# A change to a kernel

A Trainium2 kernel in Tile. Each change is traced through the code before it is run; then its result is given, and at the end why.

## The inputs

From the reference program:

~~~python
D_MODEL = 1024
BATCH = 1
SEQ = 1024
DEPTH = 1
HEAD_DIM = 64
A_Q_HEADS = 8
A_KV_HEADS = 2
A_WIDTH = A_Q_HEADS * HEAD_DIM
A_KV_WIDTH = A_KV_HEADS * HEAD_DIM
WINDOW = 128
BLOCK = 128
B_WIDTH = 256
B_BLOCKS = 4
B_BLOCK_DIM = B_WIDTH // B_BLOCKS
CONV_WIDTH = 4
LRU_C = 8.0
C_HEADS = 4
C_WIDTH = C_HEADS * HEAD_DIM
DECAY_RANK = 32
AICL_RANK = 32
VRES_RANK = 16
C_SHIFT_WIDTH = 3 * C_WIDTH + DECAY_RANK + AICL_RANK
GN_EPS = 64e-5
D_MIX = A_WIDTH + B_WIDTH + C_WIDTH
SPLIT_SIZES = (A_WIDTH, A_KV_WIDTH, A_KV_WIDTH, A_WIDTH,
               B_WIDTH, B_WIDTH,
               C_SHIFT_WIDTH, C_WIDTH)
D_IN = sum(SPLIT_SIZES)
LN_EPS = 1e-5
ALPHA = (2 * DEPTH) ** 0.25
BETA = (8 * DEPTH) ** -0.25
_first_inputs = first_inputs
_narrow_inputs = first_inputs
DEPTH_2 = 2
N_A = DEPTH_2 // 2
N_B = DEPTH_2 - N_A
N_META = 16
POOL_WINDOWS = (2, 4, 8, 16)
N_POOL_GROUPS = len(POOL_WINDOWS)
POOL_GROUP_DIM = D_MODEL // N_POOL_GROUPS
N_HEADS = 8
QK_NOPE_DIM = 128
def setup_inputs(seed=0):
    out = dict(first_inputs(seed))
    for name, value in second_inputs(seed + 1).items():
        if name != "x":
            out[name + "_2"] = value
    return out
def setup_inputs(seed=0):
    import zlib
    import numpy as np
    out = dict(_drawn_inputs(seed))
    spreads = {}
    factors = {'attn_sinks': 3.326,
     'meta_tokens_2': 3.48,
     'a_norm_2': 3.158,
     'a_scale_2': 3.119,
     'b_norm_2': 8.0,
     'b_q_norm_2': 8.0,
     'kv_norm_2': 8.0,
     'kv_lat_norm_2': 8.0,
     'router_g_bias_2': 22.047,
     'router_e_bias_2': 6.861}
    for name, (base, spread) in spreads.items():
        noise = np.random.default_rng([zlib.crc32(name.encode()), seed]).standard_normal(out[name].shape)
        drawn = base * np.exp(spread * noise) if base else spread * noise
        out[name] = __import__('jax').numpy.asarray(drawn.astype(out[name].dtype))
    for name, factor in factors.items():
        out[name] = (out[name] * factor).astype(out[name].dtype)
    return out
~~~

## The kernel

This version passes the check below. Parts that the changes do not touch are left out, as marked.

~~~python
import itertools
import numpy as np
from contextlib import ExitStack
import concourse.bacc as bacc
import concourse.bass as bass
import concourse.tile as tile
from concourse import mybir
from concourse._compat import with_exitstack
from concourse.bass_utils import run_bass_kernel_spmd
F32 = mybir.dt.float32
F32R = mybir.dt.float32r
BF16 = mybir.dt.bfloat16
# ... lines 13 to 18 left out
D = 1024
# ... lines 20 to 22 left out
NT = 9
NE = 32
FE = 256
# ... lines 26 to 74 left out
def moe_rows(lay):
    return (L, 0) if lay == 0 else (S, NMETA)
class Ctx:
    pass
def setup(K, ctx, cst):
    nc, tc = K.nc, K.tc
    K.const = ctx.enter_context(tc.tile_pool(name="const", bufs=1))
    K.small = K.moec = K.work = K.wring = None
    K.dram = ctx.enter_context(tc.tile_pool(name="dram", bufs=1, space=DRAM))
    K.ident = K.const.tile([128, 128], F32, name="ident")
# ... lines 85 to 87 left out
    K.vec = {}
    o = 0
    for name, n in VECTORS:
        K.vec[name] = vec[:, o:o + n]
# ... lines 92 to 99 left out
    K.upper_b = K.const.tile([128, 128], BF16, name="upper_b")
    nc.vector.tensor_copy(K.upper_b, K.upper)
    K.ones_b = K.const.tile([128, 128], BF16, name="ones_b")
    nc.vector.memset(K.ones_b, 1.0)
    K.mhalf = K.const.tile([128, 1], F32, name="mhalf")
    nc.vector.memset(K.mhalf, -0.5)
    K.rank8 = K.const.tile([128, 8], F32, name="rank8")
    nc.vector.tensor_scalar(K.rank8, K.iota[:, 0:8], -1.0, 8.0, op0=ALU.mult, op1=ALU.add)
    K.rank4 = K.rank8[:, 4:8]
    K.hn_d = [K.dram.tile([moe_rows(l)[0], D], F32, name=f"hn_d{l}") for l in range(2)]
    K.y_d = [K.dram.tile([2 * moe_rows(l)[0], D], F32, name=f"y_d{l}") for l in range(2)]
# ... lines 111 to 152 left out
class Weave:
    def __init__(w):
        w.t, w.streams, w.n = 0.0, [], 0
    def add(w, prio, gen, wait=0.0):
        w.n += 1
        w.streams.append([prio, w.n, w.t + wait, gen])
        w.streams.sort(key=lambda x: x[:2])
    def run(w, until):
        while not until():
            late = []
            for s in list(w.streams):
                if s[2] > w.t + 1e-6:
                    late.append(s[2])
# ... lines 166 to 178 left out
class First:
    def __init__(f, K, cst):
        f.K = K
# ... lines 182 to 212 left out
    def load_x(f):
        nc, K = f.nc, f.K
# ... lines 215 to 217 left out
        for i in range(8):
            x = f.io.tile([128, D], F32, name="x_in", tag="x_in", bufs=4)
# ... lines 220 to 277 left out
    def c_items(f, B):
# ... lines 279 to 289 left out
        for n, c0, m0 in ((2, 256, 2), (3, 0, 0), (4, 512, 4)):
            for q in range(2):
                def put(xs, n=n, q=q):
                    nc.scalar.dma_start(f.d_in[n, q * 128:(q + 1) * 128, :], xs)
                items.append(([(C_C + c0 + q * 128, 128)], lambda q=q, m0=m0, put=put: f.shifted(B, m0 + q, 128, put), None))
        return items
    def low_rank(f, B, x3):
# ... lines 297 to 303 left out
        for i in range(2):
            for q in range(2):
                o = B.tile([128, S], F32, name="wo", tag="xs", bufs=2)
# ... lines 307 to 318 left out
    def prep(f, P, u):
        nc, K, v = f.nc, f.K, f.v
# ... lines 321 to 331 left out
        sg, a, k, r, vv = l3[:, 0], l3[:, 1], l3[:, 2], l2[:, 0], l2[:, 1]
# ... lines 333 to 357 left out
        for q in range(2):
            nc.vector.tensor_tensor_scan(Ls[:, q, :], f.cst["scanm"], sg[:, q, :], 0.0, ALU.mult, ALU.add)
        e = P.tile(W, F32, name="p_e", tag="p_w", bufs=3)
        gt(sg, Ls, sg, op=ALU.subtract)
        nc.scalar.activation(e, sg, AF.Exp, scale=-HC)
# ... lines 363 to 404 left out
    def chain_init(f, R):
        nc = f.nc
        f.bk = []
        for b in range(2):
# ... lines 409 to 413 left out
            f.bk.append((bk, ar, zb))
# ... lines 415 to 443 left out
    def chain(f, R):
        nc, K, v = f.nc, f.K, f.v
# ... lines 446 to 488 left out
        for i in range(NCH):
# ... lines 490 to 540 left out
            if c == 3:
                f.W.add(1, f.chain_out(R, g, loads.pop(g)))
# ... lines 543 to 546 left out
        nc, K, v = f.nc, f.K, f.v
# ... lines 548 to 577 left out
    def gate(f, cols, m):
# ... lines 579 to 586 left out
    def lru_item(f, P, q):
        nc = f.nc
        def make():
            xb = P.tile([128, S + 3], F32, name="xb", tag="xb", bufs=1)
            nc.gpsimd.memset(xb[:, 0:3], 0.0)
            def sink(h, ps):
                nc.scalar.activation(xb[:, 3 + h * 512:515 + h * 512], ps, AF.Copy)
                if h:
                    f.xb.append(xb)
            return sink
        return [(C_XB + q * 128, 128)], make, lambda h: f.conv == 2 * q
    def lru(f, P):
        nc, K, v = f.nc, f.K, f.v
# ... lines 600 to 602 left out
        for q in range(2):
# ... lines 604 to 607 left out
            for h in range(2):
# ... lines 609 to 618 left out
                for g in range(2):
# ... lines 620 to 623 left out
                    th.append(t)
# ... lines 625 to 641 left out
        nc, K = f.nc, f.K
# ... lines 643 to 680 left out
    def swa(f, P):
        nc, K, v = f.nc, f.K, f.v
# ... lines 683 to 736 left out
        for b in range(33):
            if b < 32:
# ... lines 739 to 745 left out
                yield 0.43, max(0.0, at.get(b - 1, 0.0) - W.t - 0.43) if b else 4.7
# ... lines 747 to 753 left out
    def proj(f, tiles):
# ... lines 755 to 758 left out
        wo = f.A["w_out"][0]
        for j in range(8):
            tag = ("wraw", "whi", "wlo")[j % 3]
            raw = f.wp.tile([128, D], F32, name="woraw", tag=tag, bufs=1 if j % 3 == 0 else 2)
            if j < 4:
                nc.sync.dma_start(raw[0:64], wo[j * 64:j * 64 + 64, :])
                nc.sync.dma_start(raw[64:128], wo[256 + j * 64:256 + j * 64 + 64, :])
            else:
                nc.sync.dma_start(raw, wo[j * 128:(j + 1) * 128, :])
# ... lines 768 to 789 left out
    def out_proj(f, P, started):
        nc, K, A = f.nc, f.K, f.A
        two = lambda: [P.tile([128, 8, 128], F32R, name=n, tag=n, bufs=2) for n in ("yhi", "ylo")]
        ys = two()
        g = P.tile([128, 2, D], F32, name="lng", bufs=1)
        nc.scalar.dma_start(g[:, 0, :], A["ln_g"][0][None, :].to_broadcast([128, D]))
        nc.scalar.dma_start(g[:, 1, :], A["ln_b"][0][None, :].to_broadcast([128, D]))
# ... lines 797 to 815 left out
    def run(f, hold, ctx, started):
        nc, tc, K = f.nc, f.tc, f.K
# ... lines 818 to 823 left out
        with ExitStack() as st:
# ... lines 825 to 831 left out
            gb, gc = ([f.gate([(c + q * 128, 128)], m + q) for q in range(2)] for c, m in ((C_GB, 4), (C_GC, 6)))
            ga = [f.gate([(C_GA + m * 64, 64), (C_GA + 256 + m * 64, 64)], m) for m in range(4)]
# ... lines 834 to 866 left out
def first_max(K, v, n, rank, out, tag):
    nc = K.nc
    m = K.small.tile([128, NT, 1], F32, name="fm", tag=tag + "m", bufs=1)
    nc.vector.tensor_reduce(m, v, AX.X, ALU.max)
    eq = K.small.tile([128, NT, n], F32, name="fe", tag=tag + "e", bufs=1)
    nc.vector.tensor_tensor(eq, v, m.to_broadcast([128, NT, n]), op=ALU.is_equal)
    nc.vector.tensor_tensor(eq, eq, rank[:, None, :].to_broadcast([128, NT, n]), op=ALU.mult)
    k = K.small.tile([128, NT, 1], F32, name="fk", tag=tag + "k", bufs=1)
# ... lines 875 to 877 left out
def moe_consts(K, lay, P):
# ... lines 879 to 886 left out
    g = P.tile([128, D], F32, name="fg", bufs=1)
    nc.scalar.dma_start(g, A["ffn_norm_2"][lay][None, :].to_broadcast([128, D]))
# ... lines 889 to 891 left out
def moe_front(K, lay, P, i, x, C):
    nc = K.nc
    wr, rb, g, lg = C
    r = rows_of(i)
    t0 = tok0(i) - moe_rows(lay)[1]
# ... lines 897 to 902 left out
    rs = rstd(K, P, x[:r], r, D, "m")
# ... lines 904 to 908 left out
    hn = P.tile([128, D], F32, name="hn", tag="hn", bufs=K.hbufs)
# ... lines 910 to 914 left out
def moe_route(K, lay, lg):
    nc = K.nc
    sm, mc = K.small, K.moec
# ... lines 918 to 928 left out
    stt(sel2, oh[:, 0], -3e38, sel, op0=ALU.mult, op1=ALU.add)
    m2 = first_max(K, sel2, 8, K.rank8, oh[:, 1], "b")
    gb = goh[:, :, :, None].to_broadcast([128, NT, 4, 8])
    top2 = T("top2", [NT, 8])
    tt(top2, oh[:, 0], oh[:, 1], op=ALU.add)
    both = T("both", [NT, 32], dt=BF16)
    tt(both.rearrange("p t (g e) -> p t g e", g=4), gb, top2[:, :, None, :].to_broadcast([128, NT, 4, 8]), op=ALU.mult)
    pp = K.ps_a.tile([128, 512], F32, name="pp", tag="acc")
    nc.tensor.matmul(pp[:, 0:NT * 32], lhsT=K.upper_b, rhs=both.rearrange("p t e -> p (t e)"), start=True, stop=False)
    for k in range(1, NT):
        nc.tensor.matmul(pp[:, k * 32:NT * 32], lhsT=K.ones_b, rhs=both[:, 0:NT - k, :].rearrange("p t e -> p (t e)"),
                         start=False, stop=k == NT - 1)
    pc = K.ps_a.tile([128, 512], F32, name="pc", tag="acc")
    for k in range(NT):
        nc.tensor.matmul(pc[:, 0:32], lhsT=K.ones_b, rhs=both[:, k, :], start=k == 0, stop=k == NT - 1)
    eo = T("eo", [2, NT, 32], K.tabs, BF16)
    rhs = T("srhs", [2, NT, 3, 32], K.tabs, BF16)
    for j in (1, 0):
        (gt if j else tt)(eo[:, j].rearrange("p t (g e) -> p t g e", g=4), gb,
                          oh[:, j][:, :, None, :].to_broadcast([128, NT, 4, 8]), op=ALU.mult)
        for a in range(2):
            row = K.tok1[:, (2 * lay + a) * NT:(2 * lay + a + 1) * NT]
            gt(rhs[:, j, :, a, :], eo[:, j], row[:, :, None].to_broadcast([128, NT, 32]), op=ALU.mult)
    nc.scalar.activation(rhs[:, 1, :, 2, :], eo[:, 1], AF.Copy)
    pos = T("pos", [2, NT], K.tabs)
    for j in (1, 0):
        t = T("pt", [NT, 32])
        tt(t, pp[:, 0:NT * 32].rearrange("p (t e) -> p t e", e=32), eo[:, j], op=ALU.mult)
        nc.vector.tensor_reduce(pos[:, j, :, None], t, AX.X, ALU.add)
    cnt, cnti = T("cnt", [1], K.tabs), T("cnti", [1], K.tabs, I32)
    R = dict(pos=pos, rhs=rhs, cnt=cnti)
    R["tab"] = slot_table(K, lay, R, pos, K.tabs)
    nc.vector.tensor_reduce(cnt, pc[:, 0:32], AX.X, ALU.max)
    nc.vector.tensor_copy(cnti, cnt)
    e4, s4, d, den = T("e4", [NT, 4]), T("s4", [NT, 1]), T("gd", [NT, 1]), T("gden", [NT, 1])
    gate = R["gate"] = mc.tile([128, NT, 2], F32, name="gate")
    tt(e4, lg[:, :, 0:4], gm.to_broadcast([128, NT, 4]), op=ALU.subtract)
    nc.scalar.activation(e4, e4, AF.Exp)
    nc.vector.tensor_reduce(s4, e4, AX.X, ALU.add)
    tt(d, m2, m1, op=ALU.subtract)
    nc.scalar.activation(d, d, AF.Exp)
    stt(den, d, 1.0, s4, op0=ALU.add, op1=ALU.mult)
    nc.vector.reciprocal(gate[:, :, 0:1], den)
    tt(gate[:, :, 1:2], gate[:, :, 0:1], d, op=ALU.mult)
    return R
def slot_table(K, lay, R, pos, P):
    nc = K.nc
    ps = K.ps_a.tile([128, 512], F32, name="pst", tag="acc")
    for j in (1, 0):
        n = 32 * (2 + j)
        for i0, i1 in ((0, 5), (5, NT)):
            sh = [128, i1 - i0, 128]
            oh = K.small.tile([128, 5, 128], BF16, name="poh", tag="poh", bufs=2)
            nc.vector.tensor_tensor(oh[:, 0:i1 - i0], K.iota[:, None, :].to_broadcast(sh), pos[:, j, i0:i1, None].to_broadcast(sh),
                                    op=ALU.is_equal)
            for i in range(i0, i1):
                nc.tensor.matmul(ps[:, 0:n], lhsT=oh[:, i - i0], rhs=R["rhs"][:, j, i].rearrange("p a e -> p (a e)")[:, 0:n],
                                 start=j == 1 and i == 0, stop=j == 0 and i == NT - 1)
    row, z = (K.small.tile([128, 32], F32, name=n, tag=n, bufs=1) for n in ("trow", "tz"))
    lo = K.small.tile([128, 32], F32, name="tlo", tag="tlo", bufs=1)
    nc.vector.tensor_copy(lo, ps[:, 0:32])
    nc.vector.scalar_tensor_tensor(row, ps[:, 32:64], 16.0, lo, op0=ALU.mult, op1=ALU.add)
    nc.vector.tensor_scalar(z, row, 0.0, BIG, op0=ALU.is_equal, op1=ALU.mult)
    nc.vector.scalar_tensor_tensor(row, row, -1.0, z, op0=ALU.add, op1=ALU.add)
    tab = P.tile([128, 2, 32], I32, name="tab", bufs=1)
    nc.vector.tensor_copy(tab[:, 0], row)
    nc.vector.scalar_tensor_tensor(tab[:, 1], ps[:, 64:96], float(moe_rows(lay)[0]), row, op0=ALU.mult, op1=ALU.add)
    return tab
def load_unit(K, lay, e, k, t):
    nc, A = K.nc, K.A
    one = isinstance(e, int)
    w = lambda n: A[n][lay, e] if one else A[n][lay][bass.ds(e, 1)]
    if k < 2:
        t = t.rearrange("p (q j f) -> p q j f", q=2, j=4)
        for q, n in enumerate(("w_gate_2", "w_up_2")):
            r = w(n).rearrange("(p j) f -> p j f" if one else "o (p j) f -> p (o j) f", j=8)
            nc.sync.dma_start(t[:, q], r[:, 4 * k:4 * k + 4, :])
    else:
        t = t.rearrange("p (j d) -> p j d", j=2)
        nc.sync.dma_start(t, w("w_down_2").rearrange("(j p) d -> p j d" if one else "o (j p) d -> p (o j) d", j=2))
    return t
class Weights:
    def __init__(w, K, lay, P, n):
        w.K, w.lay, w.P, w.n, w.k, w.units = K, lay, P, n, -1, []
    def tile(w):
        w.k = (w.k + 1) % w.n
        return w.P.tile([128, 2048], F32, name="wu", tag=f"wu{w.k}", bufs=1)
    def feed(w, n=1):
        for _ in range(n):
            u = len(w.units)
            if u < 3 * NE:
                w.units.append(load_unit(w.K, w.lay, u // 3, u % 3, w.tile()))
def halves(K, src):
    r = []
    for n in ("whi", "wlo"):
        t = K.work.tile([128, 1024], F32R, name=n, tag=n, bufs=4)
        r.append(t.rearrange("p (a b c) -> p a b c", a=src.shape[1], b=src.shape[2]))
    split(K.nc, src, r[0], r[1])
    return r
def gather(K, lay, src, xg):
    K.nc.gpsimd.indirect_dma_start(out=xg, out_offset=None, in_=K.hn_d[lay],
                                   in_offset=bass.IndirectOffsetOnAxis(ap=src, axis=0),
                                   bounds_check=moe_rows(lay)[0] - 1, oob_is_err=False)
    return xg
def expert(K, lay, get, done, xg, dst, y_d):
    nc = K.nc
    xT = [K.work.tile([128, 8, 128], F32R, name=n, tag=n, bufs=2) for n in ("xThi", "xTlo")]
    for a in range(2):
        tp = K.ps_t.tile([128, 4, 128], F32, name="tp", tag="tp")
        for j in range(4):
            nc.tensor.transpose(tp[:, j, :], xg[:, (4 * a + j) * 128:(4 * a + j + 1) * 128], K.ident)
        split(nc, tp, xT[0][:, 4 * a:4 * a + 4, :], xT[1][:, 4 * a:4 * a + 4, :])
    pg = K.ps_m.tile([128, 2, FE], F32, name="pg", tag="pg")
    for b in range(4):
        if b % 2 == 0:
            gu = get(b // 2)
        hi, lo = halves(K, gu[:, :, 2 * (b % 2):2 * (b % 2) + 2, :])
        if b % 2:
            done()
        for i in range(2):
            j = 2 * b + i
            mm3(nc, pg, (xT[0][:, j, :], xT[1][:, j, :]), (hi[:, :, i, :], lo[:, :, i, :]), start=j == 0, stop=j == 7)
    sg = K.work.tile([128, FE], F32, name="sg", tag="sg", bufs=2)
    nc.scalar.activation(sg, pg[:, 0, :], AF.Silu)
    hh = K.work.tile([128, FE], F32, name="hh", tag="hh", bufs=2)
    nc.vector.tensor_tensor(hh, sg, pg[:, 1, :], op=ALU.mult)
    th = K.ps_a.tile([128, 4, 128], F32, name="th", tag="acc")
    for j in range(2):
        nc.tensor.transpose(th[:, j, :], hh[:, j * 128:(j + 1) * 128], K.ident)
    hT = [K.work.tile([128, 2, 128], F32R, name=n, tag=n, bufs=2) for n in ("hhhi", "hhlo")]
    split(nc, th[:, 0:2, :], hT[0], hT[1])
    y = K.work.tile([128, D], F32, name="ye", tag="ye", bufs=2)
    py = K.ps_m.tile([128, 2, 512], F32, name="py", tag="py", bufs=1)
    wd = get(2)
    for j in range(2):
        hi, lo = halves(K, wd[:, j:j + 1, :].rearrange("p o (q d) -> p o q d", q=2))
        for q in range(2):
            mm3(nc, py[:, q], (hT[0][:, j, :], hT[1][:, j, :]), (hi[:, 0, q, :], lo[:, 0, q, :]), start=j == 0, stop=j == 1)
# ... lines 1067 to 1073 stand in the diff
RING = 9
MORE_AT = 3
def moe_experts(K, lay, lg, w):
    nc, tc = K.nc, K.tc
    pool = K.pool
    y_d = K.y_d[lay]
    with pool("mtab") as K.tabs:
        K.xg = []
        for b in range(2):
            t = K.tabs.tile([128, D], F32, name=f"xg{b}", bufs=1)
            nc.gpsimd.memset(t, 0.0)
            K.xg.append(t)
        with pool("mrt") as K.small:
            R = moe_route(K, lay, lg)
            tab = R["tab"]
        with pool("mexp") as K.work, tc.tile_pool(name="ps_m", bufs=2, space=PSUM, reuse_waits="tile") as K.ps_m:
            K.scat = []
            xg = [gather(K, lay, tab[:, 0, e:e + 1], K.xg[e]) for e in range(2)]
            for e in range(NE):
                if e == MORE_AT:
                    moe_more(K, lay, R, y_d)
                    K.scat = []
                expert(K, lay, lambda k: w.units[3 * e + k], w.feed, xg[e], tab[:, 1, e:e + 1], y_d)
                if e + 2 < NE:
                    xg.append(gather(K, lay, tab[:, 0, e + 2:e + 3], K.xg[e % 2]))
    return R["gate"]
def moe_add(K, lay, P, h, gate):
    nc = K.nc
    y_d = K.y_d[lay]
    n = moe_rows(lay)
    yv = y_d.rearrange("(j t) d -> t j d", j=2)
    ys = {}
    def load(i):
        r, t0 = rows_of(i), tok0(i) - n[1]
        ys[i] = P.tile([128, 2, D], F32, name="yc", tag="yc", bufs=K.ybufs)
        nc.sync.dma_start(ys[i][:r], yv[t0:t0 + r])
    for i in range(lay, min(NT, lay + K.ybufs)):
        load(i)
    for i in range(lay, NT):
        r = rows_of(i)
        y = ys.pop(i)
        for j in range(2):
            nc.vector.scalar_tensor_tensor(h[i][:r], y[:r, j], gate[:r, i, j:j + 1], h[i][:r], op0=ALU.mult, op1=ALU.add)
        if i + K.ybufs < NT:
            load(i + K.ybufs)
        yield i
def moe_more(K, lay, R, y_d):
    nc, tc = K.nc, K.tc
    n = nc.values_load(R["cnt"][0:1, 0:1], min_val=0, max_val=L)
    with tc.If(n > 128):
        nblk = (n + 127) // 128
        with K.pool("mov") as K.small:
            pos = K.small.tile([128, 2, NT], F32, name="pos2", bufs=1)
            nc.vector.tensor_copy(pos, R["pos"])
            with tc.For_i(1, nblk, 1) as b:
                nc.vector.tensor_scalar(pos, pos, -128.0, None, op0=ALU.add)
                tab = slot_table(K, lay, R, pos, K.small)
                with tc.For_i(0, NE, 1) as e:
                    K.scat = []
                    get = lambda k: load_unit(K, lay, e, k, K.small.tile([128, 2048], F32, name="wo", tag="wo", bufs=1))
                    xg = K.small.tile([128, D], F32, name="xgo", bufs=1)
                    nc.gpsimd.memset(xg, 0.0)
                    sd = K.small.tile([128, 2], I32, name="sd", bufs=1)
                    nc.vector.tensor_copy(sd[:, 0:1], tab[:, 0, bass.ds(e, 1)])
                    nc.vector.tensor_copy(sd[:, 1:2], tab[:, 1, bass.ds(e, 1)])
                    expert(K, lay, get, lambda: None, gather(K, lay, sd[:, 0:1], xg), sd[:, 1:2], y_d)
WIN = (2, 4, 8, 16)
ASCALE = float((128 + 64) ** -0.5)
def second_constants():
    f = np.float32
    p = np.arange(128)
    c = {}
    band = np.zeros((128, 4, 128), f)
    halo = np.zeros((128, 4, 16), f)
    band0 = np.zeros((16, 4, 16), f)
    halo0 = np.zeros((16, 4, 16), f)
    for g, w in enumerate(WIN):
        d = p[None, :] - p[:, None]
        band[:, g] = ((d >= 0) & (d < w)) / f(w) - (d == 0)
        d = p[None, :16] + 128 - p[:, None]
        halo[:, g] = (d < w) / f(w)
        halo0[:, g] = halo[112:, g]
        t = np.arange(16)
        d = t[None, :] - t[:, None]
        band0[:, g] = ((d >= 0) & (d < w)) / np.minimum(t + 1, w)[None, :].astype(f) - (d == 0)
    c["band"] = np.concatenate([band, halo], 2)
    z = np.zeros((16, 4, 32), f)
    z[:, :, :16], z[:, :, 16:] = band0, halo0
    c["band0"] = z
    pos = np.arange(L).astype(f)
    inv = (np.float64(10000.0) ** (-(np.arange(0, 64, 2) / 64.0))).astype(f)
    ang = pos[:, None] * inv[None, :]
    cs, sn = np.cos(ang).astype(f), np.sin(ang).astype(f)
    rope = np.zeros((128, NT, 2, 64), f)
    for i in range(NT):
        r = rows_of(i)
        t = slice(tok0(i), tok0(i) + r)
        rope[:r, i, 0] = np.concatenate([cs[t], cs[t]], 1)
        rope[:r, i, 1] = np.concatenate([-sn[t], sn[t]], 1)
    c["rope"] = rope
    c["ropeq"] = np.stack([np.concatenate([cs[NMETA:].T] * 4), np.concatenate([sn[NMETA:].T, -sn[NMETA:].T] * 2)], 1)
    c["maskc"] = np.where(p[None, :] > p[:, None], -1e30, 0.0).astype(f)
    return c
def rstd(K, P, src, rows, n, tag):
    nc = K.nc
    junk = P.tile([128, n], BF16, name="jk", tag="jk" + tag, bufs=1)
    ss = P.tile([128, 3], F32, name="ss", tag="ss" + tag, bufs=3)
    nc.scalar.activation(junk[:rows], src, AF.Square, accum_out=ss[:rows, 0:1])
    nc.vector.tensor_scalar(ss[:rows, 1:2], ss[:rows, 0:1], 1.0 / n, EPS, op0=ALU.mult, op1=ALU.add)
    nc.gpsimd.tensor_tensor(ss[:rows, 2:3], ss[:rows, 1:2], K.mhalf[:rows], op=ALU.pow)
    return ss[:rows, 2:3]
def bcast_row(K, P, src, name, n=D):
    t = P.tile([128, n], F32, name=name, bufs=1)
    K.nc.scalar.dma_start(t, src[None, :].to_broadcast([128, n]))
    return t
def load_const(K, P, cst, names):
    o = {}
    for n in names:
        t = P.tile(list(cst[n].shape), F32, name="c" + n, bufs=1)
        K.nc.scalar.dma_start(t, cst[n])
        o[n] = t
    return o
def pool_mixer(K, P, cst, h):
    nc, A = K.nc, K.A
    C = load_const(K, P, cst, ("band", "band0"))
    last = None
    hna = lambda n: P.tile([128, D], F32, name=n, tag="hna", bufs=3)
    sc = hna("asc")
    nc.scalar.dma_start(sc, A["a_scale_2"][0][None, :].to_broadcast([128, D]))
    w = [P.tile([128, 4, 2, 256], F32R, name=n, bufs=1) for n in ("awhi", "awlo")]
    for a in range(2):
        gs = slice(2 * a, 2 * a + 2)
        raw = hna("awraw").rearrange("p (g j d) -> p g j d", g=2, j=2)
        nc.sync.dma_start(raw, A["a_w_2"][0][gs].rearrange("g (j p) d -> p g j d", p=128))
        s2 = sc.rearrange("p (g d) -> p g d", g=4)[:, gs, None, :].to_broadcast([128, 2, 2, 256])
        nc.vector.tensor_tensor(raw, raw, s2, op=ALU.mult)
        gn = K.vec["a_norm_2"][:, 4 * a:4 * a + 4].rearrange("p (g j) -> p g j", g=2)
        nc.vector.tensor_tensor(raw, raw, gn[:, :, :, None].to_broadcast([128, 2, 2, 256]), op=ALU.mult)
        split(nc, raw, w[0][:, gs], w[1][:, gs])
    for i in range(NT):
        r = rows_of(i)
        rs = rstd(K, P, h[i][:r], r, D, "a")
        t = hna("hna")
        nc.vector.tensor_scalar(t[:r], h[i][:r], rs, None, op0=ALU.mult)
        pp = [P.tile([128, 8, 128], F32R, name=n, tag=n, bufs=2) for n in ("pphi", "pplo")]
        halo = P.tile([128, 8, 16], F32, name="halo", tag="halo", bufs=2)
        band = C["band0"] if i == 0 else C["band"]
# ... lines 1221 to 1241 left out
class Mla:
    def __init__(m, K, cst):
        m.K, m.cst = K, cst
        m.nc, m.A = K.nc, K.A
        m.oT_d = K.dram.tile([8, 128, S], F32, name="oT_d")
        m.h_d = K.dram.tile([S, D], F32, name="h_d")
# ... lines 1248 to 1254 left out
    def gained(m, P, src, k, n, gain, name, bufs=1):
# ... lines 1256 to 1275 left out
    def front_raw(m, ring):
        m.raw = []
        for src, c in ((m.A["w_dkv_2"], 320), (m.A["b_w_dq_2"][0], 384)):
            for a in range(2):
                raw = ring.tile()[:, :4 * c].rearrange("p (j c) -> p j c", j=4)
                m.nc.sync.dma_start(raw, src[a * 512:(a + 1) * 512].rearrange("(j p) c -> p j c", p=128))
                m.raw.append(raw)
    def front_weights(m, P):
        nc, K, A, v = m.nc, m.K, m.A, m.v
        m.wf = []
        for k, c, gain in ((0, 320, v["kv_norm_2"]), (2, 384, v["b_norm_2"])):
# ... lines 1287 to 1291 left out
            m.wf.append((hi, lo))
    def front(m, P, h, tiles):
        nc, K, A, v = m.nc, m.K, m.A, m.v
# ... lines 1295 to 1297 left out
        for i in tiles:
            r = rows_of(i)
            x = h[i]
            rs = rstd(K, P, x[:r], r, D, "f")
# ... lines 1302 to 1321 left out
            late.append((i, c, cq))
            if len(late) > 1:
                m.latents(P, *late.pop(0))
        m.latents(P, *late.pop(0))
    def latents(m, P, i, c, cq):
        nc, K = m.nc, m.K
# ... lines 1328 to 1352 left out
        nc, K = m.nc, m.K
# ... lines 1354 to 1366 left out
        nc, K = m.nc, m.K
# ... lines 1368 to 1376 left out
    def r_proj(m, P, w, half, qr=None):
        nc, K = m.nc, m.K
# ... lines 1379 to 1395 left out
    def v_proj(m, P, pr, tiles, part=None):
        nc, K = m.nc, m.K
# ... lines 1398 to 1413 left out
        nc, K, A, v = m.nc, m.K, m.A, m.v
# ... lines 1415 to 1444 left out
                if todo:
                    m.values(P, *todo)
                todo = hd, p, vt, pT
            if hd < 7:
                kn, qn = nk, nq
                if hd % 2:
                    qr, vt = nr, nv[0]
        m.values(P, *todo)
    def values(m, P, hd, p, vt, pT):
        nc, K = m.nc, m.K
        po = K.ps_a.tile([128, 512], F32, name="po", tag="acc")
        last = 2 * p + 2
        order = [0, last] + list(range(1, last))
        for n, j in enumerate(order):
            r = rows_of(j)
            q0 = 128 if j == last else 0
            hs = slice((hd % 2) * 128, (hd % 2) * 128 + 128)
            mm3(nc, po[:, q0:256], (vt[0][:r, j, hs], vt[1][:r, j, hs]), (pT[0][:r, j, q0:], pT[1][:r, j, q0:]),
                start=n == 0, stop=n == len(order) - 1)
        o = P.tile([128, 256], F32, name="oT", tag="oT", bufs=3)
        nc.scalar.activation(o, po[:, :256], AF.Copy)
        nc.sync.dma_start(m.oT_d[hd, :, p * 256:(p + 1) * 256], o)
    def softmax(m, P, i, qn, qr, kn, mk, idb, pT, q0):
        nc, K = m.nc, m.K
        n = tok0(i) + 128
        ts = slice((i - 1) * 128, i * 128)
        if i < 4:
            ch = [n]
        elif i < 8:
            ch = [n // 2] * 2
        else:
            ch = [348, 348, 344]
        sc = K.ps_s.tile([128, 2, 512], F32, name="sc", tag="sc")
        parts = [sc[:, a, :w] for a, w in enumerate(ch[:2])]
        if i == 8:
            sx = K.ps_a.tile([128, 512], F32, name="sx", tag="acc")
            parts.append(sx[:, :ch[2]])
        k0 = 0
        for a, w in enumerate(ch):
            ks = slice(k0, k0 + w)
            mm3(nc, parts[a], (qn[0][:, ts], qn[1][:, ts]), (kn[0][:, ks], kn[1][:, ks]), stop=False)
            nc.tensor.matmul(parts[a], lhsT=qr[:, ts], rhs=m.kr1[:, ks], start=False, stop=False)
            end = a == len(ch) - 1
            nc.tensor.matmul(parts[a], lhsT=qr[:, ts], rhs=m.krl[:, ks], start=False, stop=not end)
            if end:
                nc.tensor.matmul(parts[a][:, w - 128:w], lhsT=idb, rhs=mk, start=False, stop=True)
            k0 += w
        s = P.tile([128, 8], F32, name="ms", tag="ms", bufs=3)
        pw = P.tile([128, L], F32, name="pw", tag="pw", bufs=2)
        two = len(ch[:2])
        nc.vector.tensor_reduce(s[:, 0:1], sc[:, 0:two, :ch[0]], AX.XY, ALU.max, negate=True)
        if i == 8:
            nc.vector.tensor_reduce(s[:, 1:2], parts[2], AX.X, ALU.max, negate=True)
            nc.vector.tensor_tensor(s[:, 0:1], s[:, 0:1], s[:, 1:2], op=ALU.min)
        n2 = two * ch[0]
        nc.scalar.activation(pw[:, 0:n2].rearrange("p (c w) -> p c w", c=two), sc[:, 0:two, :ch[0]], AF.Exp, bias=s[:, 0:1],
                             accum_out=s[:, 2:3])
        if i == 8:
            nc.scalar.activation(pw[:, n2:n], parts[2], AF.Exp, bias=s[:, 0:1], accum_out=s[:, 3:4])
            nc.vector.tensor_tensor(s[:, 2:3], s[:, 2:3], s[:, 3:4], op=ALU.add)
        nc.vector.reciprocal(s[:, 4:5], s[:, 2:3])
        nc.vector.tensor_scalar(pw[:, :n], pw[:, :n], s[:, 4:5], None, op0=ALU.mult)
        for j0 in range(0, i + 1, 4):
            j1 = min(j0 + 4, i + 1)
            tp = K.ps_t.tile([128, 4, 128], F32, name="tpP", tag="tp")
            for j in range(j0, j1):
                nc.tensor.transpose(tp[:, j - j0, :], pw[:, tok0(j):tok0(j) + 128], K.ident)
            split(nc, tp[:, :j1 - j0, :], pT[0][:, j0:j1, q0:q0 + 128], pT[1][:, j0:j1, q0:q0 + 128])
    def out_proj(m, P, h, then, ring):
        nc, K, A = m.nc, m.K, m.A
        w = [[P.tile([128, D], F32R, name=f"wo{n}{j}", bufs=1) for n in ("hi", "lo")] for j in range(8)]
        for b in range(4):
            raw = ring.tile().rearrange("p (j d) -> p j d", j=2)
            nc.gpsimd.dma_start(raw, A["b_w_o_2"][0][b * 256:(b + 1) * 256, :].rearrange("(j p) d -> p j d", p=128))
            for j in range(2):
                split(nc, raw[:, j], w[2 * b + j][0], w[2 * b + j][1])
        ys = []
        for b in range(4):
            y = ring.tile().rearrange("p (j t) -> p j t", j=8)
            nc.sync.dma_start(y, m.oT_d[:, :, b * 256:(b + 1) * 256].rearrange("j p t -> p j t"))
            ys += [y[:, :, 0:128], y[:, :, 128:256]]
        for i in range(8):
            nc.sync.dma_start(h[i + 1], m.h_d[i * 128:(i + 1) * 128, :])
        ring.feed(ring.n - 4)
        for i in range(8):
            y = [P.tile([128, 8, 128], F32R, name=n, tag=n, bufs=2) for n in ("oyhi", "oylo")]
            split(nc, ys[i], y[0], y[1])
            if i % 2:
                ring.feed()
            x = h[i + 1]
            for c in range(2):
                cs = slice(c * 512, c * 512 + 512)
                ps = K.ps_a.tile([128, 512], F32, name="po2", tag="acc")
                for j in range(8):
                    mm3(nc, ps, (y[0][:, j, :], y[1][:, j, :]), (w[j][0][:, cs], w[j][1][:, cs]), start=j == 0, stop=j == 7)
                nc.vector.tensor_tensor(x[:, cs], x[:, cs], ps, op=ALU.add)
            then(i + 1)
def final_norm(K, P, h, out, tiles):
    nc = K.nc
    g = bcast_row(K, P, K.A["final_norm_2"], "fin")
    for i in tiles:
        rs = rstd(K, P, h[i], 128, D, "n")
        o = P.tile([128, D], F32, name="fo", tag="fo", bufs=3)
        nc.vector.scalar_tensor_tensor(o, h[i], rs, g, op0=ALU.mult, op1=ALU.mult)
        nc.sync.dma_start(out[0, (i - 1) * 128:i * 128, :], o)
LAG = 3
STARTED = 2
FEED = 1
def second(K, m, cst, f, hold, hctx, out):
    tc, nc = K.tc, K.nc
    pool = K.pool = lambda n, side="left": tc.tile_pool(name=n, bufs=1, side=side, reuse_waits="tile")
    psum = lambda n, b: tc.tile_pool(name=n, bufs=b, space=PSUM, reuse_waits="tile")
    h = f.h
    h[0] = hctx.enter_context(pool("h0", "right")).tile([128, D], F32, name="h0", bufs=1)
    nc.sync.dma_start(h[0][:16], K.A["meta_tokens_2"])
    K.hbufs = 2
    K.ps_a = K.pctx.enter_context(psum("ps_a", 2))
    K.ps_t = K.pctx.enter_context(psum("ps_t", 2))
    octx, rctx = ExitStack(), ExitStack()
    K.ybufs = 2
    with pool("mc0", "right") as K.moec:
        with pool("pm", "right") as P, psum("ps_f", 2) as K.ps_f, psum("ps_p", 2) as K.ps_p:
            C = moe_consts(K, 0, P)
            with pool("Op") as O:
                proj = f.out_proj(O, STARTED)
                mix = pool_mixer(K, P, cst, h)
                fronts = [moe_front(K, 0, P, i, h[i], C) for i in range(NT)]
                def step(i, fill):
                    for _ in range(2):
                        for s in (fill, mix if i < NT else None, fronts[i - 1] if i else None):
                            if s is not None:
                                next(s)
                for i in range(8):
                    if i < LAG:
                        next(proj)
                        next(proj)
                    else:
                        step(i - LAG, proj)
            hold.close()
            w = Weights(K, 0, rctx.enter_context(pool("wr0")), RING)
            for i in range(8 - LAG, NT + 1):
                w.feed(FEED)
                step(i, None)
            w.feed(RING - FEED * (LAG + 2))
        gate = moe_experts(K, 0, C[3], w)
        m.front_raw(w)
        with pool("fw", "right") as P:
            m.front_weights(P)
            rctx.close()
            O = octx.enter_context(pool("mo"))
            m.outputs(O)
            with pool("mf") as P, psum("ps_g", 2) as K.ps_f:
                m.front(P, h, moe_add(K, 0, P, h, gate))
    hctx.close()
    with pool("ma") as P, psum("ps_q", 2) as K.ps_s:
        m.attention(P)
    octx.close()
    with pool("hp2", "right") as H, pool("mc1", "right") as K.moec:
        h = [None] + [H.tile([128, D], F32, name=f"hh{i}", bufs=1) for i in range(1, NT)]
        with pool("wr1") as R:
            w = Weights(K, 1, R, RING)
            K.hbufs = 1
            with pool("mfr", "right") as F, psum("ps_f", 3) as K.ps_f:
                C = moe_consts(K, 1, F)
                with pool("mw") as P:
                    m.out_proj(P, h, lambda i: [None for _ in moe_front(K, 1, F, i, h[i], C)], w)
            gate = moe_experts(K, 1, C[3], w)
        K.ybufs = 8
        with pool("fn") as P:
            final_norm(K, P, h, out, moe_add(K, 1, P, h, gate))
@with_exitstack
def tile_model(ctx, tc, A, cst, out):
    K = Ctx()
    K.nc, K.tc, K.A = tc.nc, tc, A
    setup(K, ctx, cst)
    m = Mla(K, cst)
    hctx = ExitStack()
    K.pctx = ctx
    hold = ExitStack()
    K.c1 = hold.enter_context(tc.tile_pool(name="c1", bufs=1))
    f = First(K, cst)
    with tc.block(schedule_with_timeline_sim=True):
        f.run(hold, hctx, STARTED)
    second(K, m, cst, f, hold, hctx, out)
_INS = ["x", "w_in", "w_out", "ln_g", "ln_b", "meta_tokens_2", "a_w_2", "a_scale_2", "b_w_dq_2", "b_w_uq_2",
        "b_w_o_2", "w_dkv_2", "w_uk_2", "w_uv_2", "ffn_norm_2", "router_g_2", "router_g_bias_2", "router_e_2",
        "router_e_bias_2", "w_gate_2", "w_up_2", "w_down_2", "final_norm_2"]
def kernel(**inputs):
    nc = bacc.Bacc("TRN2", target_bir_lowering=False, num_devices=1)
    arrays, A, C = {}, {}, {}
    given = {n: np.ascontiguousarray(inputs[n]) for n in _INS}
    given.update(packed({n: np.asarray(a) for n, a in inputs.items()}))
    for name, a in given.items():
        arrays[f"in_{name}"] = a
        A[name] = nc.dram_tensor(f"in_{name}", a.shape, mybir.dt.from_np(a.dtype), kind="ExternalInput").ap()
    cst = dict(constants())
    cst.update(first_constants())
    cst.update(second_constants())
    for name, a in cst.items():
        arrays[f"c_{name}"] = a
        C[name] = nc.dram_tensor(f"c_{name}", a.shape, F32, kind="ExternalInput").ap()
    out = nc.dram_tensor("out", (1, S, D), F32, kind="ExternalOutput").ap()
    with tile.TileContext(nc) as tc:
        tile_model(tc, A, C, out)
    r = run_bass_kernel_spmd(nc, [arrays], core_ids=[0])
    return r.results[0]["out"]
~~~

## The check

Each version is built for the chip and then run in the instruction-level simulator with its race detector on. The run must end, and the outputs must be finite and agree with the reference within bounds. A version can fail by a data race, a semaphore race, a deadlock, NaN or inf, wrong values, a read of memory that it has not written, or a refusal by the build. The simulator fills memory that was never written with NaN and refuses most reads of bytes that still belong to an earlier tile. Tile gives a tile its slot at its first write; tiles of one tag take their slots in the order in which the code first writes them, while other ready work may be reordered; a deadlock over slots is found when the kernel is built.

## Change 1, to the kernel above

~~~diff
--- before.py
+++ after.py
@@ -1067,7 +1067,7 @@
     done()
     nc.scalar.activation(y, py.rearrange("p q d -> p (q d)"), AF.Copy)
     st = nc.gpsimd.indirect_dma_start(out=y_d, out_offset=bass.IndirectOffsetOnAxis(ap=dst, axis=0),
-                                      in_=y, in_offset=None, bounds_check=2 * moe_rows(lay)[0] - 1, oob_is_err=False)
+                                      in_=y, in_offset=None, bounds_check=2 * moe_rows(lay)[0] - 1, oob_is_err=False, compute_op=ALU.add)
     for o in K.scat:
         K.tc.declare_no_dep(st.ins, o.ins, reason="other rows")
     K.scat.append(st)
~~~

### Trace

1. The diff has one hunk, in `expert`. The scatter `st = nc.gpsimd.indirect_dma_start(out=y_d, ...)` gains `compute_op=ALU.add`. It touches the DRAM tile `y_d` (`y_d0` with 2·L rows or `y_d1` with 2·S rows, each D = 1024 F32), the SBUF tile `y` (tag "ye", bufs=2) and the index column `dst`. No shape, tag, bank or index changes.

2. Legality of the operand. The issuing engine is gpsimd, so this is SWDGE; the Trainium skill's DMA page ties per-element accumulate during DMA to SWDGE only. Source `y` is F32 and `y_d` is F32, so no cast is involved. The page also speaks of an indirect scatter with accumulate-add as a form that exists. The build has no printed reason to refuse.

3. What does the new form read? A plain scatter writes rows `y_d[dst[p]]`. An accumulating one reads the old row, adds `y[p]`, and writes the sum. So who writes `y_d` before the first scatter? The allocation is `K.y_d = [K.dram.tile([2 * moe_rows(l)[0], D], F32, name=f"y_d{l}") for l in range(2)]`. The printed uses are `y_d = K.y_d[lay]` in `moe_experts`, the scatter in `expert`, and the load `nc.sync.dma_start(ys[i][:r], yv[t0:t0 + r])` in `moe_add`. None is a memset or a fill DMA. The only gpsimd memsets in `moe_experts` are on `xg0` and `xg1`, which are SBUF.

4. Could a left-out line zero `y_d`? Lines 111 to 152 are not printed. The printed plain scatter needs no zeroing: each token has two choices, `oh[:, 0]` and `oh[:, 1]`, and `tab[:, 1]` is `ps[:, 64:96] * rows + row`, so row t or rows + t is written for each token and choice. A zero pass of 2·1040·4096 bytes would serve nothing there. The verdict rests on the printed lines, which show no initialising write.

5. First trip by hand, layer 0, e = 0. `gather` fills `xg[0]`; the matmuls give `py`; `nc.scalar.activation(y, py...)` writes all 128 rows of `y`. The scatter runs with `bounds_check=2 * moe_rows(lay)[0] - 1`; unused slots hold a huge index through BIG in `z`, and are skipped by `oob_is_err=False`. For a valid slot, say token 7 as first choice, the destination row is 7 or L + 7. That row of `y_d0` has had no write, so the read half of the accumulate meets never-written memory. The simulator fills such memory with NaN.

6. How does that surface: as a refused read or as NaN? The refusal described is for bytes that still belong to an earlier tile. `y_d0` comes from the bufs=1 `dram` pool under a distinct name, so no earlier tile's bytes lie there; the fill is NaN. NaN + y is NaN, stored in row 7. `moe_add` then computes `y[:r, j] * gate + h[i]`, which would make `h` NaN, and `front`, `attention` and the final norm would carry it to `out`, unless a check stops the run first. If the simulator counts the DMA's read of uninitialised DRAM as a fault by itself, the same event is a read of unwritten memory instead.

7. Middle and last trips: e = 16 and e = 31 do the same with other rows, so every row of `y_d0` that holds a result is NaN. Layer 1 repeats it on `y_d1`.

8. Is there a race as well? `K.tc.declare_no_dep(st.ins, o.ins, reason="other rows")` removes the order between scatters, and the DMA page warns that an accumulate beside another access of the same bytes loses writes. The destinations must then overlap for harm. Each (token, choice) pair has one expert and one position, so the valid rows are disjoint, and within one DMA the indices are unique. A race checker that takes the whole `y_d` as the access would face the same whole-tensor write/write pairs before the change; the new read half adds read/write pairs between the same scatters. Data-dependent rows are disjoint, so no true conflict arises.

9. Space is unchanged, and the `y` slot's release still waits on the scatter.

10. Ranking: the read of unwritten `y_d` occurs on every schedule, at the first scatter. The forecast is that NaN appears there and in the output; a refusal of that read as unwritten memory is the close alternative, and a race is far less likely.

Verdict before the run: it produces NaN or inf (chance of passing: 4 in 100).

### Result

The version produced NaN or inf.

~~~text
NonfiniteError: y_d0_76 has 32768 nan elements, 100%
~~~

## Trying a fix

Steps 3 and 5 found it. `y_d0_76` is the tile `y_d0`, which `compute_op=ALU.add` now reads unwritten; 32768 NaN elements, 100%, equal 32 rows of D = 1024. A repair that keeps the accumulate must zero every row of each layer's `y_d` before its first scatter.

~~~diff
--- before.py
+++ after.py
@@ -1084,4 +1084,8 @@
             nc.gpsimd.memset(t, 0.0)
             K.xg.append(t)
+        ny = 2 * moe_rows(lay)[0]
+        for o in range(0, ny, 128):
+            r = min(128, ny - o)
+            nc.sync.dma_start(y_d[o:o + r, :], K.xg[0][:r])
         with pool("mrt") as K.small:
             R = moe_route(K, lay, lg)
~~~

Seventeen plain DMAs cover the 2080 rows of layer 0 and sixteen the 2048 of layer 1, from the zeroed `xg0`, so each accumulate adds to 0. The first gather overwrites `xg0` and so waits for all of them on the queue that later issues the scatters. No SBUF space is added. The remaining risk is that the undeclared order between scatters, now reading as well, is reported as a race; disjoint rows make that unlikely. Chance of passing: 77 in 100.

The patched version passed the check.

The run confirms the cure: with every row of `y_d` zeroed first, each accumulate adds to 0. It passed in the simulator, while the patched version was not run on a chip. The accumulate is kept whole; given up is the freedom of the first gather, which now waits for the zero writes that read `xg0`. No other printed scatter needs mending.

## Why change 1 failed

The deciding rule joins two things. As the Trainium skill's DMA page states, an accumulate reads its destination and writes it later; and the check fills unwritten memory with NaN.

Before the change the scatter only wrote rows, so the old contents of `y_d` never entered a result.

A chip run would likely be harmed as well, though not run: the add would take in whatever the DRAM held, and no printed line of the failing version makes that zero.

The trace in hindsight. Step 3 decided it. Step 4 rested on left-out lines; the result settles that doubt, since the destination held NaN. The result also settles step 2's legality question for this build, and step 6's choice between NaN and a refused read.

Step 5 has one false detail: "token 7 as first choice, the destination row is 7 or L + 7". The offset column is filled only by `rhs[:, 1, :, 2, :]`, the second choice, so a first choice goes to row 7 alone. The cause does not depend on it.

The spread in steps 6 and 7 to `out`, to later experts and to `y_d1` is not shown by the message. Step 8 expected no true conflict between scatters, and the patched version, which keeps the accumulate and `declare_no_dep`, passed with the race detector on.

To carry over. When a scatter gains an accumulate operand, look for the write that initialises its destination before the first scatter. A buffer that plain writes fill completely may have none.
